# A change to a kernel

A Trainium2 kernel in raw Bass. Each change is traced through the code before it is run; then its result is given, and at the end why.

## The inputs

From the reference program:

~~~python
D_MODEL = 1024
BATCH = 1
SEQ = 512
DEPTH = 2
DEC_BATCH = 8
DEC_SEQ = 4
PAST_LEN = 1024
PAGE_SIZE = 128
N_AB_LAYERS = (DEPTH + 1) // 2
N_C_LAYERS = DEPTH // 2
N_HEADS_A = 8
HEAD_DIM_A = 64
ATTN_W = N_HEADS_A * HEAD_DIM_A
MOBA_BLOCK = 256
MOBA_TOPK = 3
Q_CHUNK = 32
CONV_CH = D_MODEL // 2
CONV_W = 3
IN_AB = 3 * ATTN_W + 3 * CONV_CH
CHUNK_C = 128
N_GROUPS_C = 8
C_WIDTH = D_MODEL
C_GROUP = C_WIDTH // N_GROUPS_C
D_FF = 4 * D_MODEL
EPS = 1e-6
kernel_name = "moba_shortconv_gmlp_hybrid_step"
_drawn_inputs = setup_inputs
def setup_inputs(seed: int = 0) -> dict:
    key = jax.random.key(seed)
    ks = jax.random.split(key, 24)
    n_pages = PAST_LEN // PAGE_SIZE
    n_used = DEC_BATCH * n_pages
    n_pool = n_used + n_used // 4
    page_table = jax.random.permutation(ks[0], n_pool)[:n_used].reshape(DEC_BATCH, n_pages).astype(jnp.int32)
    def nrm(k, shape, scale=1.0):
        return jax.random.normal(k, shape, jnp.float32) * scale
    return {
        "x_prompt": nrm(ks[1], (BATCH, SEQ, D_MODEL)),
        "x_sample": nrm(ks[2], (DEC_BATCH, DEC_SEQ, D_MODEL)),
        "cache_k": nrm(ks[3], (N_AB_LAYERS, n_pool, PAGE_SIZE, N_HEADS_A, HEAD_DIM_A)),
        "cache_v": nrm(ks[4], (N_AB_LAYERS, n_pool, PAGE_SIZE, N_HEADS_A, HEAD_DIM_A)),
        "state_conv": nrm(ks[5], (N_AB_LAYERS, DEC_BATCH, CONV_W - 1, CONV_CH)),
        "page_table": page_table,
        "c_prompt": nrm(ks[6], (BATCH, D_MODEL)),
        "c_sample": nrm(ks[7], (DEC_BATCH, D_MODEL)),
        "norm_g": 1.0 + nrm(ks[8], (DEPTH, 2, D_MODEL), 0.02),
        "w_ada": nrm(ks[9], (DEPTH, D_MODEL, 6 * D_MODEL), D_MODEL ** -0.5),
        "b_ada": nrm(ks[10], (DEPTH, 6 * D_MODEL), 0.02),
        "w_in_ab": nrm(ks[11], (N_AB_LAYERS, D_MODEL, IN_AB), D_MODEL ** -0.5),
        "conv_w": nrm(ks[12], (N_AB_LAYERS, CONV_W, CONV_CH), CONV_W ** -0.5),
        "w_out_ab": nrm(ks[13], (N_AB_LAYERS, ATTN_W + CONV_CH, D_MODEL), (ATTN_W + CONV_CH) ** -0.5),
        "w_in_c": nrm(ks[14], (N_C_LAYERS, D_MODEL, 2 * C_WIDTH), D_MODEL ** -0.5),
        "g_v": 1.0 + nrm(ks[15], (N_C_LAYERS, C_WIDTH), 0.02),
        "w_s": nrm(ks[16], (N_C_LAYERS, N_GROUPS_C, CHUNK_C, CHUNK_C), CHUNK_C ** -0.5),
        "b_s": 1.0 + nrm(ks[17], (N_C_LAYERS, N_GROUPS_C, CHUNK_C), 0.02),
        "w_out_c": nrm(ks[18], (N_C_LAYERS, C_WIDTH, D_MODEL), C_WIDTH ** -0.5),
        "w_ff1": nrm(ks[19], (DEPTH, D_MODEL, D_FF), D_MODEL ** -0.5),
        "w_ff2": nrm(ks[20], (DEPTH, D_FF, D_MODEL), D_FF ** -0.5),
        "g_final": 1.0 + nrm(ks[21], (D_MODEL,), 0.02),
    }
def setup_inputs(seed=0):
    import zlib
    import numpy as np
    out = dict(_drawn_inputs(seed))
    spreads = {}
    factors = {'g_v': 2.883, 'b_s': 7.503, 'g_final': 2.733}
    for name, (base, spread) in spreads.items():
        noise = np.random.default_rng([zlib.crc32(name.encode()), seed]).standard_normal(out[name].shape)
        drawn = base * np.exp(spread * noise) if base else spread * noise
        out[name] = __import__('jax').numpy.asarray(drawn.astype(out[name].dtype))
    for name, factor in factors.items():
        out[name] = (out[name] * factor).astype(out[name].dtype)
    return out
~~~

## The kernel

This version passes the check below. Parts that the changes do not touch are left out, as marked.

~~~python
import concourse.bass as bass
from concourse import mybir
from contextlib import ExitStack
import numpy as np
D = 1024
KC = D // 128
NH, HD = 8, 64
SEQ = 512
NB, NT = 8, 4
PAGE, NPAGES = 128, 8
PAST = PAGE * NPAGES
POOL_PAGES = 80
NTOK = SEQ + NB * NT
# ... lines 14 to 22 left out
def trunk_kernel(nc, a, out):
# ... lines 24 to 29 left out
    def place(name, shape, dt=f32, at=None):
        size = 4 * int(np.prod(shape[1:]))
        if at is None:
            at = top[0]
            top[0] += (size + 31) // 32 * 32
        return nc.alloc_sbuf_tensor_at(name, shape, dt, offset=at)
    raw = place("raw_panels", [128, 2, KC, 256])
    w_hi = place("w_hi", [128, WSLOTS, KC, 128], f32r)
    w_lo = place("w_lo", [128, WSLOTS, KC, 128], f32r)
# ... lines 39 to 45 stand in the diff
    pT = place("pT", [128, 2, 8, 128], at=A0)
    o_tmp = place("o_tmp", [128, 512], at=A0 + 8192)
    v_own = place("v_own", [16, 2, 512], at=A0 + 10240)
    k_tok = place("k_tok", [128, 4, 512], at=A0)
    C0 = A0 + 8192
    u_pad = place("u_pad", [128, 2 + SEQ], at=C0)
    u_smp = place("u_smp", [128, NB, 6], at=C0 + 2080)
    acc_cv = place("acc_cv", [128, NTOK], at=C0 + 2304)
    t_cv = place("t_cv", [128, NTOK], at=C0 + 4480)
    gv_row = place("gv_row", [128, D], at=A0)
    bs_row = place("bs_row", [128, 8, 128], at=A0 + 4096)
    ws_T = place("ws_T", [128, 8, 128], at=A0 + 8192)
# ... lines 58 to 60 left out
    B0 = top[0]
# ... lines 62 to 69 left out
    x_tok = place("x_tok", [128, 4, D], at=B0)
    xs_tok = place("xs_tok", [32, D], at=B0 + 16384)
# ... lines 72 to 78 left out
    ident = place("ident", [128, 128])
    ones = place("ones", [128, 128])
# ... lines 81 to 85 left out
    rep4 = place("rep4", [4, 32])
    blk_mask = place("blk_mask", [32, 32])
    tri = place("tri", [128, 128])
    vec_rows = place("vec_rows", [128, 128], at=B0 + 24576)
# ... lines 90 to 96 stand in the diff
    adaT = place("adaT", [128, 96, 9])
    amod = place("amod", [128, KC, 9])
    eps_t = place("eps", [128, 1])
    past_off = place("past_off", [128, 4])
    slope_row = place("slope_row", [128, 1])
    cv_state = place("cv_state", [128, 4, 18])
# ... lines 103 to 108 stand in the diff
    hf = place("hf", [128, 2, NTOK], at=S0 + 4352)
    lnt = place("lnt", [128, NTOK], at=S0 + 8704)
    rstd = place("rstd", [128, NTOK], at=S0 + 10880)
    uu = place("uu", [128, 2, NTOK], at=S0 + 13056)
    rel = place("rel", [128, 2, NTOK], at=S0)
    ffv = place("ffv", [128, NTOK], at=S0 + 4352)
    ada_sb = place("ada_sb", [128, 512], at=S0 + 17408)
    ssq = place("ssq", [128, NTOK], at=S0 + 19456)
    t_up = place("t_up", [128, 2, NTOK], at=S0 + 21632)
    kv_ring = place("kv_ring", [128, 8, 512], at=S0)
    s_sb = place("s_sb", [128, PAST + 16], at=S0 + 16384)
    q_bd = place("q_bd", [128, 2, 4, 128], at=S0 + 20544)
    pT_own = place("pT_own", [16, 2, 128], at=S0 + 24640)
    o2 = place("o2", [128, 2, HD], at=S0 + 25664)
    sm = place("sm", [128, 2, 32], at=S0 + 26176)
# ... lines 124 to 139 left out
    with ctx:
        G = [ctx.enter_context(nc.psum_tensor(f"gemm{i}", [128, 1024], f32)) for i in range(2)]
        XA = ctx.enter_context(nc.psum_tensor("aux_ps", [128, 2, 512], f32))
        ST = ctx.enter_context(nc.psum_tensor("stat_ps", [128, 2, 512], f32))
        AP, TP = XA[:, 0, :], XA[:, 1, :]
        def sem(name):
            return ctx.enter_context(nc.semaphore(name))
        raw_in = [sem("raw_in0"), sem("raw_in1")]
        hi_done, lo_done = sem("hi_done"), sem("lo_done")
        unit_done = sem("unit_done")
        psum_free = sem("psum_free")
        res_tmp, relu_r, relu_hi, hid_rdy = sem("res_tmp"), sem("relu_r"), sem("relu_hi"), sem("hid_rdy")
        up_t, up_ff, v_t, gt_t = sem("up_scaled"), sem("up_squared"), sem("v_scaled"), sem("gate_scaled")
        ada0_in = [sem(f"ada0_in{k}") for k in range(KC)]
        ada_in = [sem("ada_in0"), sem("ada_in1")]
        ada_used, ada_copied, ada_tp, ada_T = sem("ada_used"), sem("ada_copied"), sem("ada_tp"), sem("ada_T")
# ... lines 156 to 165 stand in the diff
        y_out = sem("y_out")
        tma_pe, tma_ev = sem("tma_pe"), sem("tma_ev")
        tmb_pe, tmb_ev = sem("tmb_pe"), sem("tmb_ev")
        st_in, gm_in, ws_in = sem("st_in"), sem("gm_in"), sem("ws_in")
        pg_in = [sem(f"pg_in{i}") for i in range(8)]
        page_free = sem("page_free")
        qz, q_rdy, kt_act, kt_dve, s_pe = sem("q_zero"), sem("q_rdy"), sem("kt_act"), sem("kt_dve"), sem("s_pe")
        sd = [sem("s_dve0"), sem("s_dve1")]
        s_exp, p_pe, p_act, o_pe, o2_pe = sem("s_exp"), sem("p_pe"), sem("p_act"), sem("o_pe"), sem("o2_pe")
        own_pe, own_sb = sem("own_pe"), sem("own_sb")
        a_s, a_max, a_nrm, a_exp, a_tp, a_ev, a_ev2, a_o, a_out, mix_hi, mix_rdy = (sem(n) for n in (
            "att_scores", "att_maxima", "att_normalised", "att_exp", "att_tp", "att_ev", "att_ev_dve", "att_o", "att_out", "mix_hi", "mix_rdy"))
        cv, cv_pe, cv_ev = sem("conv_pool"), sem("conv_pe"), sem("conv_ev")
        w_pe, w_dve, v_pe, v_act, v_dve, g_pe, g_s, g_hi, g_lo = (sem(n) for n in (
# ... lines 180 to 190 left out
        SHIFT = [0, 24, 48, 72]
# ... lines 192 to 194 left out
        def per_row(rows):
            return rows.unsqueeze(2).broadcast_to([128, NB, NT])
# ... lines 197 to 199 left out
        VB = [XA[:, :, :], ST[:, :, :]]
# ... lines 201 to 205 left out
        STALL = ST[:, :, :].rearrange("p a n -> p (a n)")[:, 512 - T0W:512 - T0W + NTOK]
        KTB = [BANKS[2], BANKS[3]]
        TMB = [BANKS[2], BANKS[3], ST[:, 0, :], ST[:, 1, :]] * 2
# ... lines 209 to 213 left out
        def k_pos(g, n):
            return 32 * g + n + (4 if g and n >= 24 else 0)
        def v_pos(g, n):
            return 96 + n if g else (56 + n if n < 4 else 64 + n)
# ... lines 218 to 224 stand in the diff
        def mix_src(c):
            return ab[:, c, :] if c < 4 else ab[:, 8 + c, :]
        block = ctx.enter_context(nc.Block())
        @block.sync
        def _(sp):
            sp.dma_start(c_rows[0:1, :], a["c_prompt"]).then_inc(c_in, 16)
            sp.dma_start(c_rows[1:9, :], a["c_sample"]).then_inc(c_in, 16)
            sp.dma_start(ident[:, :], a["k_ident"]).then_inc(c_in, 16)
            for tt in range(4):
                sp.dma_start(x_tok[:, tt, :], a["x_prompt"][0, 128 * tt:128 * tt + 128, :]).then_inc(x_in, 16)
            sp.dma_start(xs_tok[:, :], a["x_sample"].rearrange("b t n -> (b t) n")).then_inc(x_in, 16)
            sp.dma_start(vec_rows[0:96, :], a["b_ada"].rearrange("l (c n) -> (l c) n", n=128)).then_inc(vec_in, 16)
            sp.dma_start(vec_rows[96:128, :], a["norm_g"].rearrange("l s (c n) -> (l s c) n", n=128)).then_inc(vec_in, 16)
            sp.dma_start(vec_rows2[:, :], a["conv_w"].rearrange("l w (c n) -> (l w c) n", n=128)).then_inc(vec_in, 16)
            def load_panel(p, slot, src, wait=True):
                if wait:
                    sp.wait_ge(lo_done, 2 * p - 2)
                sp.dma_start(raw[:, slot, :, :], src).then_inc(raw_in[slot], 16)
            def two_panels(p, view, col, rows=None):
                for s in range(2):
# ... lines 245 to 251 stand in the diff
                             (slope_row, "k_slope_row"), (rep4, "k_rep4"), (blk_mask, "k_blk_mask"), (tri, "k_tri"),
                             (pages_ix, "page_order")):
                sp.dma_start(dst[:, :], a[src]).then_inc(const_in, 16)
            AB_PANEL = [0, 256, 512, 768, 1024, 1280, 2048, 2304, 2560, 2816, 1536, 1792]
            def ab_panel(p):
                load_panel(p, p % 2, panel["in_ab"][:, :, AB_PANEL[p]:AB_PANEL[p] + 256])
            def load_pages(cache, m0, n, pos):
                _, page = nc.values_load_multi_w_load_instructions(pages_ix[0:1, m0:m0 + n], engines=(mybir.EngineType.SP,),
                                                                   min_val=0, max_val=POOL_PAGES - 1)
                for i in range(n):
                    sp.wait_ge(page_free, pos + i + 1)
                    sp.dma_start(kv_ring[:, (pos + i) % 8, :],
# ... lines 264 to 270 left out
            sp.wait_ge(const_in, 16 * N_CONST)
            sp.wait_ge(norm[0]["h"], KC)
# ... lines 273 to 314 left out
            for tt in range(4):
                sp.wait_ge(fin["y"], tt + 1)
                sp.dma_start(out["y_prompt"][0, 128 * tt:128 * tt + 128, :], y_all[:, tt, :]).then_inc(y_out, 16)
            sp.wait_ge(fin["y"], 5)
            sp.dma_start(out["y_sample"].rearrange("b t n -> (b t) n"), y_all[0:32, 4, :]).then_inc(y_out, 16)
            sp.wait_ge(y_out, 80)
            sp.wait_ge(out_done, 16 * N_STORES)
        @block.gpsimd
        def _(pool):
            def load_parts(c, part):
                pool.wait_ge(ada_used, c - 1)
                pool.dma_start(ada_w[:, c % 2, :].rearrange("p (h n) -> p h n", h=2),
                               ada_half[:, c % 8, part:part + 3:2, :]).then_inc(ada_in[c % 2], 16)
            def load_ada(c, slot, src):
                pool.wait_ge(ada_used, c - 1)
                pool.dma_start(ada_w[:, slot, :], src).then_inc(ada_in[slot], 16)
            ada_half = a["w_ada"][0].rearrange("(k p) (h n) -> p k h n", p=128, n=1024)
            ada_v = [a["w_ada"][l].rearrange("(k p) (g n) -> g p k n", p=128, n=2048) for l in range(2)]
            def add_squares(s, m):
                pool.wait_ge(s["sq"], m + 1)
                if m > 1:
                    pool.wait_ge(s["acc"], m - 1)
                nc.gpsimd.tensor_tensor(ssq[:, :], ssq[:, :], sq[:, m % 2, :], ALU.add).then_inc(s["acc"], 1)
            def norm_apply(nn):
                s = norm[nn]
                base = SHIFT[nn]
                for c in range(KC):
                    pool.wait_ge(s["u"], c + 1)
                    if c >= 2:
# ... lines 344 to 358 stand in the diff
            for c in range(10, 16):
                load_parts(c, 2)
            for g in range(2):
                pool.wait_ge(tma_ev, g + 1)
                pool.dma_start(out["v_sample"][0, 4 * g:4 * g + 4].rearrange("b t h d -> (b t) (h d)"),
                               v_own[:, g, :]).then_inc(out_done, 16)
            for g in range(2):
# ... lines 366 to 432 left out
            pool.wait_ge(ada_used, 48)
            pool.dma_start(ws_raw[:, :, :], a["w_s"][0].rearrange("g t s -> t g s")).then_inc(ws_in, 16)
            pool.dma_start(gv_row[:, :], a["g_v"].broadcast_to([128, D])).then_inc(gm_in, 16)
            pool.dma_start(bs_row[:, :, :].rearrange("p g t -> p (g t)"),
                           a["b_s"].rearrange("l g t -> l (g t)").broadcast_to([128, D])).then_inc(gm_in, 16)
# ... lines 438 to 447 left out
        def _(act):
            A = nc.scalar.activation
            def split_hi(u):
                q, s = u
                act.wait_ge(raw_in[(s // 2) % 2], 16 * q + 16)
                if not (isinstance(q, int) and 4 * q + s < 4):
                    act.wait_ge(unit_done, UD0 + 4 * q + s - 3)
                A(w_hi[:, s, :, :], raw[:, (s // 2) % 2, :, 128 * (s % 2):128 * (s % 2) + 128], ACT.Copy).then_inc(hi_done, 1)
# ... lines 456 to 461 left out
            def copy_out(t, slot, dst, idx):
                act.wait_ge(unit_done, UD0 + t + 1)
                A(dst[:, ds(idx, 1), :], gall[slot].unsqueeze(1), ACT.Copy).then_inc(psum_free, 1)
            def step_relu(q, s, j, m):
# ... lines 466 to 471 left out
                A(hid[:, ds(m, 1), 0, :], rel[:, s % 2, :].unsqueeze(1), ACT.Square).then_inc(relu_hi, 1)
            def step_none(q, s):
                split_hi(ahead(q, s))
            def ada_copy(g, dst=ada_sb):
                act.wait_ge(ada_used, 8 * g + 8)
                act.wait_ge(ada_tp, g)
                A(dst[:, :], AP[:, :], ACT.Copy).then_inc(ada_copied, 1)
            def square(s, m):
                if m == 0:
                    A(ssq[:, :], x[:, m, :], ACT.Square).then_inc(s["sq"], 1)
                    return
                if m >= 3:
                    act.wait_ge(s["acc"], m - 2)
                A(sq[:, m % 2, :], x[:, m, :], ACT.Square).then_inc(s["sq"], 1)
            def norm_rstd(s, dst=rstd):
                act.wait_ge(s["st"], 1)
                A(lnt[:, :], STALL, ACT.Ln, bias=eps_t[:, 0:1], scale=1.0 / D).then_inc(s["rs"], 1)
                act.wait_ge(s["rs"], 1)
                A(dst[:, :], lnt[:, :], ACT.Exp, scale=-0.5).then_inc(s["rs"], 1)
            def y_hi(s, c):
                act.wait_ge(s["y"], 2 * c + 2)
                A(hn[:, c, 0, 0:NTOK], uu[:, c % 2, :], ACT.Copy).then_inc(s["yh"], 1)
            def shift_hi(nn, T, groups):
                act.wait_ge(ada_T, groups)
                act.wait_ge(unit_done, UD0 + T)
                A(hn[:, :, 0, NTOK:NTOK + NROW], adaT[:, SHIFT[nn]:SHIFT[nn] + KC, :], ACT.Copy)
                A(hn[:, :, 0, NTOK + NROW:NTOK + NROW + 1], adaT[:, SHIFT[nn]:SHIFT[nn] + KC, 0:1],
                  ACT.Copy).then_inc(norm[nn]["sh"], 1)
# ... lines 500 to 517 left out
            def early_relu(q, s, j, m, n):
# ... lines 519 to 521 left out
                A(rel[:, s % 2, 0:SEQ], t_up[:, s % 2, 0:SEQ], ACT.Relu, bias=b_col[:, s % 2, 0:1])
                A(rel[:, s % 2, SEQ:], t_up[:, s % 2, SEQ:], ACT.Relu).then_inc(relu_r, 1)
                act.wait_ge(relu_r, j + 1)
                A(hid[:, ds(m, 1), 0, :], rel[:, s % 2, :].unsqueeze(1), ACT.Square).then_inc(relu_hi, 1)
            def apply_chunk(nn, c):
                s = norm[nn]
                sh = SHIFT[nn]
                act.wait_ge(s["u"], c + 1)
                if c >= 2:
                    act.wait_ge(s["h"], c - 1)
# ... lines 532 to 561 stand in the diff
                return t if t < 12 else (t + 4 if t < 20 else t - 8)
            def k_even(g, n):
                act.wait_ge(page_free, 8 + k_pos(g, n) + 1)
                if n % 8 == 0 and (g or n):
                    act.wait_ge(s_pe, 4 * g + n // 8)
                b, pg = n // 2 % 4, n % 2
                A(kT[:, :, b, 128 * pg:128 * pg + 128], KTB[0].rearrange("p (r n) -> p r n", r=4), ACT.Copy).then_inc(kt_act, 1)
            def exp_sample(g):
                act.wait_ge(sd[g], SD_EXP)
                A(s_sb[:, :], s_sb[:, :], ACT.Exp, bias=sm[:, g, 9:10], scale=SCALE, accum_out=sm[:, g, 10:11]).then_inc(s_exp, 1)
            def p_copy(g, i):
                act.wait_ge(p_pe, 3 * g + i + 1)
                if i < 2:
                    A(pT[:, g, 4 * i:4 * i + 4, :], TP.rearrange("p (j n) -> p j n", j=4), ACT.Copy).then_inc(p_act, 1)
                else:
                    A(pT_own[:, g, :], TP[0:16, 0:128], ACT.Copy).then_inc(p_act, 1)
# ... lines 578 to 592 left out
            for i in range(4):
                act.wait_ge(tma_pe, i + 1)
                dst = v_own if i < 2 else k_own
                A(dst[:, i % 2, :], TP[0:16, :], ACT.Copy).then_inc(tma_ev, 1)
# ... lines 597 to 601 left out
            for t in range(13, 18):
                if t == 17:
                    act.wait_ge(cv_pe, 1)
                    A(st_T[:, :, :].rearrange("p c r -> p (c r)"), TP[:, 0:64], ACT.Copy).then_inc(cv_ev, 1)
# ... lines 606 to 609 left out
            for i in range(8):
                act.wait_ge(tmb_pe, i + 1)
                dst = k_tok if i < 4 else v_tok
                A(dst[:, i % 4, :], TMB[i], ACT.Copy).then_inc(tmb_ev, 1)
            def exps(h):
                act.wait_ge(a_max, MAX_STEPS * (h + 1))
                for i in range(4):
                    sl = P[:, h % 2, QOFF[i]:QOFF[i] + 128 * (i + 1)]
                    A(sl, sl, ACT.Exp, bias=pm[:, h % 2, 4 + i:5 + i], scale=SCALE,
                      accum_out=pm[:, h % 2, 8 + i:9 + i]).then_inc(a_exp, 1)
            def mix(n0, n1):
                for c in MIX[n0:n1]:
# ... lines 622 to 625 left out
                    A(mix_hi_t[:, c, :], mix_src(c), ACT.Copy).then_inc(mix_hi, 1)
# ... lines 627 to 654 left out
            def token_chunk(c):
# ... lines 656 to 660 left out
                for tt in range(5):
                    m = 128 if tt < 4 else 32
                    src = VB[c % 2][:, 0, 128 * tt:128 * tt + 128] if tt < 4 else VB[c % 2][0:32, 1, 0:128]
# ... lines 664 to 711 left out
            def v_rms(tt):
# ... lines 713 to 716 left out
                A(junk[0:m, :], VB[tt % 2][0:m, :, :].rearrange("p a n -> p (a n)"), ACT.Square,
                  accum_out=vst[0:m, 0, tt:tt + 1]).then_inc(v_act, 1)
# ... lines 719 to 721 left out
                A(vst[0:m, 2, tt:tt + 1], vst[0:m, 1, tt:tt + 1], ACT.Exp, scale=-0.5).then_inc(v_act, 1)
# ... lines 723 to 727 left out
            for m in range(8):
# ... lines 729 to 731 left out
                A(hid[:, m, 0, :], gated[:, :], ACT.Copy).then_inc(g_hi, 1)
# ... lines 733 to 736 left out
            act.wait_ge(fin["rs"], 1)
            A(fin_r[:, 1, :], fin_r[:, 0, :], ACT.Ln, bias=eps_t[:, 0:1]).then_inc(fin["rs"], 1)
            act.wait_ge(fin["rs"], 2)
            A(fin_r[:, 2, :], fin_r[:, 1, :], ACT.Exp, scale=-0.5).then_inc(fin["rs"], 1)
        @block.vector
        def _(dve):
            V = nc.vector
            def split_lo(u):
                q, s = u
                dve.wait_ge(hi_done, 4 * q + s + 1)
                V.tensor_tensor(w_lo[:, s, :, :], raw[:, (s // 2) % 2, :, 128 * (s % 2):128 * (s % 2) + 128],
                                w_hi[:, s, :, :].bitcast(f32), ALU.subtract).then_inc(lo_done, 1)
# ... lines 749 to 752 left out
            def step_relu(q, s, j, m):
# ... lines 754 to 757 left out
                V.scalar_tensor_tensor(ffv[:, :], gall[s % 2], 0.0, rel[:, s % 2, :],
                                       ALU.max, ALU.mult).then_inc(psum_free, 1)
# ... lines 760 to 763 left out
            def step_resid(q, s, r, m, gate, last=False, between=None):
# ... lines 765 to 771 left out
                V.tensor_tensor(bt(rtmp[:, :]), bt(gs[s % 2]),
                                per_row(adaT[:, ds(gate + m, 1), 1:9].rearrange("p a r -> p (a r)")), ALU.mult).then_inc(res_tmp, 1)
                xp = x[:, ds(m, 1), 0:SEQ].rearrange("p a n -> p (a n)")
                V.scalar_tensor_tensor(xp, gp[s % 2], adaT[:, ds(gate + m, 1), 0:1].rearrange("p a r -> p (a r)"), xp,
                                       ALU.mult, ALU.add).then_inc(res_tmp, 1)
                dve.wait_ge(res_tmp, 2 * r + 1)
                xs = x[:, ds(m, 1), SEQ:].rearrange("p a n -> p (a n)")
                V.tensor_tensor(xs, xs, rtmp[:, :], ALU.add).then_inc(psum_free, 1)
            def ada_turn(g):
                dve.wait_ge(ada_tp, g + 1)
                for m in range(4):
                    ins = V.tensor_tensor(
                        adaT[:, ds(16 * g, 16), :].rearrange("p (j m) r -> p j m r", m=4)[:, :, m, :],
                        TP[:, 128 * m:128 * m + 128].rearrange("p (j r) -> p j r", j=4)[:, :, 0:9],
                        vec[:, ds(16 * g, 16)].rearrange("p (j m) -> p j m", m=4)[:, :, m].unsqueeze(2).broadcast_to([128, 4, 9]),
                        ALU.add)
                ins.then_inc(ada_T, 1)
            def norm_mod(nn, groups):
                s = norm[nn]
                base = SHIFT[nn]
                dve.wait_ge(ada_T, groups)
                V.scalar_tensor_tensor(amod[:, :, :], adaT[:, base + 8:base + 16, :], 1.0,
                                       vec[:, 96 + 8 * nn:104 + 8 * nn].unsqueeze(2).broadcast_to([128, KC, 9]),
                                       ALU.add, ALU.mult).then_inc(s["mod"], 1)
                dve.wait_ge(s["mod"], 1)
            def front(nn, c):
# ... lines 798 to 804 stand in the diff
                dve.wait_ge(s["hi"], c + 1)
                V.tensor_tensor(hn[:, c, 1, 0:NTOK], hf[:, c % 2, :], hn[:, c, 0, 0:NTOK].bitcast(f32),
                                ALU.subtract).then_inc(s["h"], 1)
            def turn_parts(g, bases):
                dve.wait_ge(ada_tp, g + 1)
                for m in range(4):
                    for half, base in enumerate(bases):
                        ins = V.tensor_tensor(
                            adaT[:, base:base + 8, :].rearrange("p (j m) r -> p j m r", m=4)[:, :, m, :],
                            TP[:, 128 * m:128 * m + 128].rearrange("p (j r) -> p j r", j=4)[:, 2 * half:2 * half + 2, 0:9],
# ... lines 815 to 830 stand in the diff
                    dve.wait_ge(s["yh"], c - 1)
                dve.wait_ge(psum_free, 2 + t + 1)
                V.tensor_scalar(uu[:, c % 2, 0:SEQ], x[:, c, 0:SEQ], amod[:, c, 0:1], None, ALU.mult).then_inc(s["y"], 1)
                V.tensor_tensor(bt(uu[:, c % 2, SEQ:]), bt(x[:, c, SEQ:]), per_row(amod[:, c, 1:9]), ALU.mult).then_inc(s["y"], 1)
            def y_back(nn, c):
                s = norm[nn]
                dve.wait_ge(s["yh"], c + 1)
                V.tensor_tensor(hn[:, c, 1, 0:NTOK], uu[:, c % 2, :], hn[:, c, 0, 0:NTOK].bitcast(f32),
                                ALU.subtract).then_inc(s["yl"], 1)
            def resid_and_y(T, nn, groups, r0, gate):
                s = norm[nn]
# ... lines 842 to 859 left out
            def early_relu(q, s, j, m, n):
# ... lines 861 to 865 left out
                V.tensor_tensor(t_up[:, s % 2, :], gall[s % 2], rstd[:, :], ALU.mult).then_inc(up_t, 1)
                V.tensor_copy(b_col[:, s % 2, :], gb[s % 2]).then_inc(up_t, 1)
                dve.wait_ge(up_t, 3 * n + 2)
                V.tensor_tensor(bt(t_up[:, s % 2, SEQ:]), bt(t_up[:, s % 2, SEQ:]), per_row(b_col[:, s % 2, 1:9]),
                                ALU.add).then_inc(up_t, 1)
                dve.sem_inc(psum_free, 1)
                dve.wait_ge(relu_r, j + 1)
                V.tensor_tensor(ffv[:, :], rel[:, s % 2, :], rel[:, s % 2, :], ALU.mult).then_inc(up_ff, 1)
                dve.wait_ge(up_ff, n + 1)
                dve.wait_ge(relu_hi, j + 1)
                V.tensor_tensor(hid[:, ds(m, 1), 1, :], ffv[:, :].unsqueeze(1),
                                hid[:, ds(m, 1), 0, :].bitcast(f32), ALU.subtract).then_inc(hid_rdy, 1)
# ... lines 878 to 900 stand in the diff
            dve.wait_ge(psum_free, 2 + 4)
            dve.wait_ge(qz, 1)
            for g in range(2):
                for hh in range(2):
                    rows = slice(64 * hh, 64 * hh + 64)
                    qd = q_bd[rows, g, :, :].rearrange("p r (b h t) -> p r b h t", b=4, h=8)
                    for pr in range(4):
                        ins = V.tensor_scalar(qd[:, pr, :, 2 * pr + hh, :],
                                              ab[rows, pr, SEQ + 16 * g:SEQ + 16 * g + 16].rearrange("p (b t) -> p b t", t=NT),
                                              1.0, None, ALU.mult)
# ... lines 911 to 949 left out
            def block_maxima(g):
                for blk in range(4):
                    cols = s_sb[:, 256 * blk:256 * blk + 256]
                    did(g, V.tensor_tensor_reduce(out=cols, in0=cols, in1=sm[:, g, 20 + blk:21 + blk].broadcast_to([128, 256]),
                                                  scale=1.0, scalar=-3e38, op0=ALU.add, op1=ALU.max,
                                                  accum_out=sm[:, g, 24 + blk:25 + blk]))
# ... lines 956 to 973 left out
            def place_o(g):
                dve.wait_ge(o2_pe, g + 1)
                for hh in range(2):
                    rows = slice(64 * hh, 64 * hh + 64)
                    src = TP[rows, 0:128].rearrange("p (b h t) -> p b h t", b=4, h=8)
# ... lines 979 to 1016 left out
            def maxima(h):
# ... lines 1018 to 1026 left out
                for i in range(4):
                    w = 128 * (i + 1)
                    V.tensor_tensor_reduce(
                        out=P[:, hp, QOFF[i]:QOFF[i] + w], in0=SCB[i], in1=dist_h[:, 384 - 128 * i:512],
                        scale=1.0, scalar=-3e38, op0=ALU.add, op1=ALU.max, accum_out=pm[:, hp, i:i + 1]).then_inc(a_max, 1)
# ... lines 1032 to 1183 left out
            V.tensor_reduce(fin_r[:, 0, :], fin_ss[:, :, :].rearrange("p c t -> p t c"), AX.X, ALU.add).then_inc(fin["rs"], 1)
# ... lines 1185 to 1191 left out
        def _(pe):
            mm, tr = nc.tensor.matmul, nc.tensor.transpose
            def of(buf):
                return lambda k, part, c0, n: buf[:, k, part, c0:c0 + n]
# ... lines 1196 to 1216 left out
            def pair(q, rhs, wait_k, korder=range(KC)):
                t = 4 * q
                pe.wait_ge(lo_done, t + 2)
                pe.wait_ge(psum_free, t + 2)
                for n, k in enumerate(korder):
                    wait_k(n)
                    for s in range(2):
                        products(t + s, s, s, k, rhs, n == 0, n == KC - 1)
            def ada_chunk(g, k, first=False):
                pe.wait_ge(ada_in[k % 2], 64 * (g - 1) + 16 * (k // 2) + 16)
                if k == 0:
                    pe.wait_ge(ada_copied, g)
# ... lines 1229 to 1231 left out
                ins.then_inc(ada_used, 1)
            def ada_turn(g, src=ada_sb):
                pe.wait_ge(ada_copied, g + 1)
                pe.wait_ge(ada_T, g)
                for m in range(4):
                    ins = tr(TP[:, 128 * m:128 * m + 128], src[:, 128 * m:128 * m + 128], ident[:, :])
                ins.then_inc(ada_tp, 1)
# ... lines 1239 to 1247 left out
            def norm_stats(s):
                pe.wait_ge(s["acc"], 6)
                pe.wait_ge(s["sq"], 7)
                for out, cols in zip(STB, (slice(0, T0W), slice(T0W, NTOK))):
                    mm(out, ones[:, :], ssq[:, cols], start=True, stop=False)
                pe.wait_ge(s["sq"], 8)
                for out, cols in zip(STB, (slice(0, T0W), slice(T0W, NTOK))):
                    ins = mm(out, ones[:, :], sq[:, 1, cols], start=False, stop=True)
                ins.then_inc(s["st"], 1)
# ... lines 1257 to 1260 left out
            pe.wait_ge(c_in, 48)
            for k in range(KC):
                ins = tr(AP[:, 9 * k:9 * k + 9], c_rows[:, 128 * k:128 * k + 128], ident[0:9, 0:9])
            ins.then_inc(pe_c, 1)
            pe.wait_ge(x_in, 80)
# ... lines 1266 to 1292 stand in the diff
                before = (32 * g + n) // 2
                if before:
                    pe.wait_ge(kt_dve if n % 2 else kt_act, before)
                for pr in range(4):
                    ins = tr(KTB[n % 2][:, 128 * pr:128 * pr + 128], kv_ring[:, pos % 8, 128 * pr:128 * pr + 128], ident[:, :])
# ... lines 1298 to 1309 left out
            def own_scores():
                pe.wait_ge(psum_free, 2 + 8)
                pe.wait_ge(ada_copied, 2)
# ... lines 1313 to 1317 left out
            def p_turn(g, i):
                if i == 0:
                    pe.wait_ge(sd[g], SD_P)
                    pe.wait_ge(tma_ev, 4) if g else pe.wait_ge(ada_T, 2)
# ... lines 1322 to 1329 left out
            def v_quad(g, j):
# ... lines 1331 to 1336 left out
                for b in range(4):
                    mm(AP[32 * b:32 * b + 32, :], pT[:, g, j, 32 * b:32 * b + 32], kv_ring[:, v_pos(g, 4 * j + b) % 8, :],
                       start=(j == 0), stop=False, skip_group_check=True).then_inc(page_free, 1)
            def own_values(g):
                mm(AP, pT_own[:, g, :], v_own[:, g, :], start=False, stop=True, skip_group_check=True).then_inc(o_pe, 1)
            def turn_o(g):
                pe.wait_ge(sd[g], SD_O2)
                tr(TP[:, 0:128], o2[:, :, :].rearrange("p a d -> p (a d)"), ident[:, :]).then_inc(o2_pe, 1)
            def own_turn(i):
                c0, g = (8, i) if i < 2 else (4, i - 2)
                pe.wait_ge(tma_ev, i) if i else pe.wait_ge(psum_free, 2 + 12)
# ... lines 1348 to 1354 stand in the diff
            ada_chunk(1, 2)
            ada_chunk(1, 3)
            unit(0, 3, of(hn))
            ada_chunk(1, 4)
            ada_chunk(1, 5)
            pe.wait_ge(psum_free, 2 + 4)
            def page_unit(t):
                g, quarter = (t - 4) // 4, t % 4
                def between(k):
                    if k == 0:
                        k_page(g, 8 * quarter)
                    if k < 7:
                        k_page(g, 8 * quarter + k + 1)
                    if t == 9 and 4 <= k < 7:
                        p_turn(0, k - 4)
# ... lines 1370 to 1535 left out
            def v_turn(tt):
# ... lines 1537 to 1541 left out
                for ch in range(KC):
                    m = 128 if tt < 4 else 32
                    src = tok(v_T, ch, tt) if tt < 4 else v_T[:, ch, SEQ:]
# ... lines 1545 to 1620 left out
~~~

## The check

Each version is built for the chip and then run in the instruction-level simulator with its race detector on. The run must end, and the outputs must be finite and agree with the reference within bounds. A version can fail by a data race, a semaphore race, a deadlock, NaN or inf, wrong values, a read of memory that it has not written, or a refusal by the build. The simulator fills memory that was never written with NaN and refuses most reads of bytes that still belong to an earlier tile.

## Change 1, to the kernel above

~~~diff
--- before.py
+++ after.py
@@ -39,7 +39,7 @@
     x = place("x_resid", [128, KC, NTOK])
     H0 = top[0]
     hn = place("h_split", [128, KC, 2, NX], f32r)
-    ada_h = place("ada_early_h", [128, 4, 2048], at=H0)
+    ada_1 = place("ada_first", [128, KC, 1024], at=H0)
     y_all = place("y_tok", [128, 5, D], at=H0)
     A0 = top[0]
     ada_w = place("ada_w", [128, 2, 2048])
@@ -90,7 +90,8 @@
     vec_rows2 = place("vec_rows2", [12, 128], at=B0 + 25088)
     vec = place("vec", [128, 140])
     pages_ix = place("pages_ix", [1, 128], i32)
-    ada_b = place("ada_early_b", [128, 2, 2048], at=B0 + 26624)
+    ada_2a = place("ada_second_a", [128, 4, 1024], at=A0)
+    ada_2b = place("ada_second_b", [128, 4, 1024], at=B0 + 26624)
     c_rows = place("c_rows", [9, D], at=B0 + 20480)
     cT = place("cT", [128, KC, 32])
     b_col = place("b_col", [128, 2, NROW])
@@ -103,6 +104,9 @@
     st_T = place("st_T", [128, 4, 16])
     rtmp = place("rtmp", [128, 32])
     S0 = top[0]
+    x_junk = place("x_junk", [128, D], at=S0)
+    x_ss = place("x_ss", [128, 3, 5], at=S0 + 22208)
+    x_diag = place("x_diag", [128, 5, 128], at=S0 + 22272)
     c_exp = place("c_exp", [128, KC, 9], at=S0 + 21632)
     c_tr = place("c_tr", [128, KC, 9], at=S0 + 21920)
     sq = place("sq", [128, 2, NTOK], at=S0)
@@ -156,10 +160,12 @@
         c_in, vec_in, const_in, x_in = sem("c_in"), sem("vec_in"), sem("const_in"), sem("x_in")
         pe_c, pe_vec, act_c, dve_c, dve_init, dve_vec = (sem("pe_c"), sem("pe_vec"), sem("act_c"), sem("dve_c"),
                                                         sem("dve_init"), sem("dve_vec"))
-        pe_x, x_cp, x_cs = sem("pe_x"), sem("x_cp"), sem("x_cs")
-        APPLY = ("u", "s1", "s2", "hf", "hi", "h")
+        pe_x, x_cp, x_sq, x_rs, x_dg = sem("pe_x"), sem("x_cp"), sem("x_squares"), sem("x_rms"), sem("x_diag")
+        half_pe, half_cp, half_tp, half_T = sem("half_pe"), sem("half_copied"), sem("half_turned"), sem("half_T")
+        APPLY = ("u", "sm", "hf", "hi", "h")
         EARLY = ("y", "yh", "yl", "sh", "sl")
-        NORM_KEYS = [("mod", "sq", "acc", "st", "rs") + k for k in (APPLY, APPLY + EARLY, EARLY, APPLY + EARLY)]
+        NORM_KEYS = [("mod", "st", "rs") + APPLY]
+        NORM_KEYS += [("mod", "sq", "acc", "st", "rs") + k for k in (APPLY + EARLY, EARLY, APPLY + EARLY)]
         norm = [{k: sem(f"norm{n}_{k}") for k in keys} for n, keys in enumerate(NORM_KEYS)]
         fin = {k: sem(f"fin_{k}") for k in ("zero", "g", "tp", "sq", "rs", "y")}
         out_done = sem("out_done")
@@ -218,7 +224,7 @@
         CV_STEPS = 14
         N_STORES = 2 + 2 + 4 + 4 + 2 + 1
         N_CONST = 12
-        ADA0 = [ada_w[:, 0, :], ada_w[:, 1, :]] + [ada_h[:, i, :] for i in range(4)] + [ada_b[:, i, :] for i in range(2)]
+        ADA0 = [[ada_1[:, k, :] for k in range(KC)], [ada_2a[:, k, :] for k in range(4)] + [ada_2b[:, k, :] for k in range(4)]]
         KV_OUT = 4
         MIX = [0, 1, 4, 2, 5, 6, 7, 3]
         LO_AT = [4, 5, 6, 7, 0, 1, 2, 3]
@@ -245,7 +251,7 @@
                     src = view[:, :, ds(col + 256 * s, 256)] if rows is None else view[:, ds(rows, KC), ds(col + 256 * s, 256)]
                     load_panel(p + s, s, src)
             load_panel(0, 0, panel["in_ab"][:, :, 0:256], wait=False)
-            sp.wait_ge(ada0_in[6], 16)
+            sp.wait_ge(ada0_in[3], 32)
             load_panel(1, 1, panel["in_ab"][:, :, 256:512], wait=False)
             for dst, src in ((dist, "k_dist"), (head_mask, "k_head_mask"), (own_bias, "k_own_bias"), (slopes, "k_slopes"),
                              (rank4, "k_rank4"), (k_row, "k_row"), (past_off, "k_past_off"),
@@ -344,15 +350,16 @@
                         pool.wait_ge(s["h"], c - 1)
                         pool.wait_ge(s["hi"], c - 1)
                     nc.gpsimd.tensor_tensor(bt(hf[:, c % 2, SEQ:]), bt(uu[:, c % 2, SEQ:]),
-                                            per_row(amod[:, c, 1:9]), ALU.mult).then_inc(s["s1"], 1)
-                    pool.wait_ge(s["s1"], c + 1)
+                                            per_row(amod[:, c, 1:9]), ALU.mult).then_inc(s["sm"], 1)
+                    pool.wait_ge(s["sm"], 2 * c + 1)
                     nc.gpsimd.tensor_tensor(bt(hf[:, c % 2, SEQ:]), bt(hf[:, c % 2, SEQ:]),
-                                            per_row(adaT[:, base + c, 1:9]), ALU.add).then_inc(s["s2"], 1)
+                                            per_row(adaT[:, base + c, 1:9]), ALU.add).then_inc(s["sm"], 1)
             pool.wait_ge(c_in, 48)
-            for k in range(KC):
-                pool.dma_start(ADA0[k], ada_v[0][0, :, k, :]).then_inc(ada0_in[k], 16)
-            for m in range(1, 7):
-                add_squares(norm[0], m)
+            ada_col = a["w_ada"][0].rearrange("(k p) (s h n) -> p k s h n", p=128, h=2, n=512)
+            for half in range(2):
+                for k in range(KC):
+                    pool.dma_start(ADA0[half][k].rearrange("p (s n) -> p s n", s=2),
+                                   ada_col[:, k, 0:2, half, :]).then_inc(ada0_in[k], 16)
             for c in (8, 9):
                 load_parts(c, 2)
             norm_apply(0)
@@ -532,30 +539,37 @@
                 A(hf[:, c % 2, 0:SEQ], uu[:, c % 2, 0:SEQ], ACT.Identity,
                   bias=adaT[:, sh + c, 0:1], scale=amod[:, c, 0:1]).then_inc(s["hf"], 1)
                 act.wait_ge(s["hf"], c + 1)
-                act.wait_ge(s["s2"], c + 1)
+                act.wait_ge(s["sm"], 2 * c + 2)
                 A(hn[:, c, 0, 0:NTOK], hf[:, c % 2, :], ACT.Copy).then_inc(s["hi"], 1)
-            def norm_apply(nn, between=None):
-                for c in range(KC):
-                    apply_chunk(nn, c)
-                    if between and c == 5:
-                        between()
             act.preload_act_table_set("natural_log_exp_and_others")
             act.wait_ge(pe_c, 1)
-            act.wait_ge(dve_init, 3)
+            act.wait_ge(dve_init, 4)
             A(c_exp[:, :, :], AP[:, 0:72].rearrange("p (k r) -> p k r", r=9), ACT.Exp, scale=-1.0).then_inc(act_c, 1)
             A(c_tr[:, :, :], AP[:, 0:72].rearrange("p (k r) -> p k r", r=9), ACT.Copy).then_inc(act_c, 1)
-            for c in range(KC):
-                act.wait_ge(pe_x, c + 1)
-                A(x[:, c, SEQ:], G[c % 2][:, 512:544], ACT.Copy).then_inc(x_cs, 1)
-            for c in range(KC):
-                act.wait_ge(x_cp, c + 1)
-                act.wait_ge(x_cs, c + 1)
-                square(norm[0], c)
+            act.wait_ge(x_in, 80)
+            for tt in range(5):
+                m, src = (128, x_tok[:, tt, :]) if tt < 4 else (32, xs_tok[:, :])
+                if tt:
+                    act.wait_ge(x_sq, tt)
+                A(x_junk[0:m, :], src, ACT.Square, accum_out=x_ss[0:m, 0, tt:tt + 1]).then_inc(x_sq, 1)
+            act.wait_ge(x_sq, 5)
+            A(x_ss[:, 1, :], x_ss[:, 0, :], ACT.Ln, bias=eps_t[:, 0:1], scale=1.0 / D).then_inc(x_rs, 1)
+            act.wait_ge(x_rs, 1)
+            A(x_ss[:, 2, :], x_ss[:, 1, :], ACT.Exp, scale=-0.5).then_inc(x_rs, 1)
             split_hi((0, 0))
             split_hi((0, 1))
-            norm_rstd(norm[0])
-            ada_copy(0)
-            norm_apply(0, lambda: split_hi((0, 2)))
+            act.wait_ge(norm[0]["st"], 1)
+            A(rstd[:, 0:SEQ], ST[:, 0, :], ACT.Copy).then_inc(norm[0]["rs"], 1)
+            A(rstd[:, SEQ:], ST[:, 1, 0:32], ACT.Copy).then_inc(norm[0]["rs"], 1)
+            act.wait_ge(half_pe, 1)
+            A(ada_sb[:, 0:256], AP[:, 0:256], ACT.Copy).then_inc(half_cp, 1)
+            for c in range(4):
+                apply_chunk(0, c)
+            act.wait_ge(ada_used, 8)
+            A(ada_sb[:, 256:512], AP[:, 256:512], ACT.Copy).then_inc(ada_copied, 1)
+            split_hi((0, 2))
+            for c in range(4, KC):
+                apply_chunk(0, c)
             for t in range(4):
                 step_copy(t // 4, t % 4, t)
             def idx_of(t):
@@ -798,7 +812,7 @@
                 s = norm[nn]
                 if c >= 2:
                     dve.wait_ge(s["hf"], c - 1)
-                    dve.wait_ge(s["s1"], c - 1)
+                    dve.wait_ge(s["sm"], 2 * c - 3)
                 V.tensor_tensor(uu[:, c % 2, :], x[:, c, :], rstd[:, :], ALU.mult).then_inc(s["u"], 1)
             def back(nn, c):
                 s = norm[nn]
@@ -815,16 +829,6 @@
                             vec[:, base:base + 8].rearrange("p (j m) -> p j m", m=4)[:, :, m].unsqueeze(2).broadcast_to([128, 2, 9]),
                             ALU.add)
                 ins.then_inc(ada_T, 1)
-            def norm_apply(nn, groups, between=None):
-                norm_mod(nn, groups)
-                dve.wait_ge(norm[nn]["rs"], 2)
-                front(nn, 0)
-                for c in range(KC):
-                    if between and c == 6:
-                        between()
-                    if c + 1 < KC:
-                        front(nn, c + 1)
-                    back(nn, c)
             def y_front(nn, c, t):
                 s = norm[nn]
                 if c >= 2:
@@ -878,23 +882,59 @@
             V.memset(cT[:, :, :], 0.0).then_inc(dve_init, 1)
             V.memset(ones[:, :], 1.0).then_inc(dve_init, 1)
             V.memset(eps_t[:, :], EPS).then_inc(dve_init, 1)
+            V.memset(x_ss[:, 0, :], 1.0).then_inc(dve_init, 1)
             dve.wait_ge(act_c, 2)
             V.tensor_scalar(c_exp[:, :, :], c_exp[:, :, :], 1.0, None, ALU.add).then_inc(dve_c, 1)
             dve.wait_ge(dve_c, 1)
             V.reciprocal(c_exp[:, :, :], c_exp[:, :, :]).then_inc(dve_c, 1)
             dve.wait_ge(dve_c, 2)
-            dve.wait_ge(dve_init, 3)
+            dve.wait_ge(dve_init, 4)
             V.tensor_tensor(cT[:, :, 0:9], c_tr[:, :, :], c_exp[:, :, :], ALU.mult).then_inc(dve_c, 1)
             for c in range(KC):
                 dve.wait_ge(pe_x, c + 1)
-                V.tensor_copy(x[:, c, 0:SEQ], G[c % 2][:, 0:SEQ]).then_inc(x_cp, 1)
+                V.tensor_copy(x[:, c, :], G[c % 2][:, 0:NTOK]).then_inc(x_cp, 1)
+                if c == 4:
+                    dve.wait_ge(c_in, 48)
+                    dve.wait_ge(x_rs, 2)
+                    for tt in range(5):
+                        V.tensor_scalar(x_diag[:, tt, :], ident[:, :], x_ss[:, 2, tt:tt + 1], None, ALU.mult).then_inc(x_dg, 1)
             dve.wait_ge(pe_vec, 1)
             V.tensor_copy(vec[:, :], TP[:, 0:140]).then_inc(dve_vec, 1)
             split_lo((0, 0))
             split_lo((0, 1))
             dve.wait_ge(dve_vec, 1)
-            ada_turn(0)
-            norm_apply(0, 1, lambda: split_lo((0, 2)))
+            def half_turn(half):
+                dve.wait_ge(half_tp, 1) if half == 0 else dve.wait_ge(ada_tp, 1)
+                for m in range(2):
+                    for part in range(2):
+                        base = 8 * part + 4 * half
+                        ins = V.tensor_tensor(
+                            adaT[:, base:base + 4, :].rearrange("p (j m) r -> p j m r", m=2)[:, :, m, :],
+                            TP[:, 256 * half + 128 * m:256 * half + 128 * m + 128]
+                            .rearrange("p (j r) -> p j r", j=4)[:, 2 * part:2 * part + 2, 0:9],
+                            vec[:, base:base + 4].rearrange("p (j m) -> p j m", m=2)[:, :, m].unsqueeze(2).broadcast_to([128, 2, 9]),
+                            ALU.add)
+                ins.then_inc(ada_T if half else half_T, 1)
+                dve.wait_ge(ada_T if half else half_T, 1)
+                c0 = 4 * half
+                V.scalar_tensor_tensor(amod[:, c0:c0 + 4, :], adaT[:, 8 + c0:12 + c0, :], 1.0,
+                                       vec[:, 96 + c0:100 + c0].unsqueeze(2).broadcast_to([128, 4, 9]),
+                                       ALU.add, ALU.mult).then_inc(norm[0]["mod"], 1)
+                dve.wait_ge(norm[0]["mod"], half + 1)
+            half_turn(0)
+            dve.wait_ge(norm[0]["rs"], 2)
+            front(0, 0)
+            for c in range(4):
+                if c + 1 < 4:
+                    front(0, c + 1)
+                back(0, c)
+            half_turn(1)
+            split_lo((0, 2))
+            front(0, 4)
+            for c in range(4, KC):
+                if c + 1 < KC:
+                    front(0, c + 1)
+                back(0, c)
             V.memset(q_bd[:, :, :, :], 0.0).then_inc(qz, 1)
             for t in range(4):
                 step_copy(t // 4, t % 4)
@@ -1266,27 +1306,44 @@
             for c in range(KC):
                 if c >= 2:
                     pe.wait_ge(x_cp, c - 1)
-                    pe.wait_ge(x_cs, c - 1)
                 for tt in range(4):
                     tr(G[c % 2][:, 128 * tt:128 * tt + 128], x_tok[:, tt, 128 * c:128 * c + 128], ident[:, :])
                 tr(G[c % 2][:, 512:544], xs_tok[:, 128 * c:128 * c + 128], ident[0:32, 0:32]).then_inc(pe_x, 1)
             pe.wait_ge(vec_in, 48)
             tr(TP[:, 0:128], vec_rows[:, :], ident[:, :])
             tr(TP[:, 128:140], vec_rows2[:, :], ident[0:12, 0:12]).then_inc(pe_vec, 1)
-            pe.wait_ge(dve_init, 3)
+            pe.wait_ge(dve_init, 4)
+            pe.wait_ge(x_dg, 5)
+            for tt in range(4):
+                mm(ST[:, 0, 128 * tt:128 * tt + 128], ones[:, :], x_diag[:, tt, :], start=True, stop=True)
+            mm(ST[:, 1, 0:32], ones[0:32, :], x_diag[0:32, 4, 0:32], start=True, stop=True).then_inc(norm[0]["st"], 1)
             pe.wait_ge(dve_c, 3)
-            for k in range(KC):
-                pe.wait_ge(ada0_in[k], 16)
-                for j in range(4):
-                    ins = mm(AP[32 * j:32 * j + 32, :], cT[:, k, :], ADA0[k][:, 512 * j:512 * j + 512],
-                             start=(k == 0), stop=(k == KC - 1))
-                ins.then_inc(ada_used, 1)
-                if k == 4:
-                    norm_stats(norm[0])
-            pe.wait_ge(dve_vec, 1)
-            ada_turn(0)
-            def from_norm(n):
-                return lambda k: pe.wait_ge(norm[n]["h"], k + 1)
+            def half_products(half):
+                if half:
+                    pe.wait_ge(half_cp, 1)
+                for k in range(KC):
+                    pe.wait_ge(ada0_in[k], 16 * half + 16)
+                    for j in range(4):
+                        ins = mm(AP[32 * j:32 * j + 32, 256 * half:256 * half + 256], cT[:, k, :],
+                                 ADA0[half][k][:, 256 * j:256 * j + 256], start=(k == 0), stop=(k == KC - 1))
+                    if half:
+                        ins.then_inc(ada_used, 1)
+                if half == 0:
+                    ins.then_inc(half_pe, 1)
+            def half_turn(half):
+                pe.wait_ge(ada_copied, 1) if half else pe.wait_ge(half_cp, 1)
+                pe.wait_ge(half_T, 1) if half else pe.wait_ge(dve_vec, 1)
+                for m in range(2):
+                    ins = tr(TP[:, 256 * half + 128 * m:256 * half + 128 * m + 128],
+                             ada_sb[:, 256 * half + 128 * m:256 * half + 128 * m + 128], ident[:, :])
+                ins.then_inc(ada_tp if half else half_tp, 1)
+            half_products(0)
+            half_turn(0)
+            def first_rows(n):
+                if n == 4:
+                    half_products(1)
+                    half_turn(1)
+                pe.wait_ge(norm[0]["h"], n + 1)
             def k_page(g, n):
                 pos = k_pos(g, n)
                 pe.wait_ge(pg_in[pos % 8], 16 * (pos // 8) + 16)
@@ -1348,7 +1405,7 @@
                 for ch in range(4):
                     ins = tr(TP[0:16, 128 * ch:128 * ch + 128], ab[:, c0 + ch, SEQ + 16 * g:SEQ + 16 * g + 16], ident[:, :])
                 ins.then_inc(tma_pe, 1)
-            pair(0, of(hn), from_norm(0))
+            pair(0, of(hn), first_rows)
             ada_chunk(1, 0)
             ada_chunk(1, 1)
             unit(0, 2, of(hn))
~~~

### Trace

1. Hunks in order.
 - `ada_1` (8×1024 floats) at H0 replaces `ada_h`.
 - `ada_2a` at A0 and `ada_2b` at B0+26624 replace `ada_b`.
 - `x_junk`, `x_ss` and `x_diag` are added in the S0 scratch area.
 - Semaphores: `x_sq`, `x_rs`, `x_dg`, four `half_*`; norm 0 loses `sq` and `acc`; `s1`/`s2` merge into `sm`.
 - `ADA0` becomes two lists of eight.
 - SP waits `ada0_in[3]` at 32.
 - Pool: `sm` counts two per chunk, sixteen half DMAs, no `add_squares` for norm 0.
 - ACT: sums of squares by token, `rstd` copied from ST, `ada_sb` copied in halves, chunks in two groups of four.
 - DVE: `x_ss` memset, full-width x copy, `x_diag`, `half_turn`, split `front`/`back`.
 - PE: diagonal matmuls into ST, `half_products`, `half_turn`, `first_rows` inside `pair(0, ...)`.

2. Do the new weight buffers fit? `ada_1` takes 8·1024·4 = 32768 bytes. `hn` has 8·2·NX·4 bytes, and NX is at least 553 from the slices used (NTOK = 544 plus nine rows), so at least 35392. `ada_2a` takes 16384, the size of `ada_w`; `ada_2b` takes 16384, the size of the old `ada_b`. Nothing grows.

3. Can `hn` overwrite weights still in use? The first write is the ACT Copy in `apply_chunk(0, 0)`. ACT first executes `act.wait_ge(half_pe, 1)`, and `half_pe` is on the last matmul of half 0. TensorE matmuls complete in program order, so all reads of `ada_1` are done.

4. Scratch bytes relative to S0: `x_junk` 0–4096, `c_exp` 21632–21920, `c_tr` 21920–22208, `x_ss` 22208–22268, `x_diag` 22272–24832. They are disjoint. `q_bd` (20544–24640) covers part of `x_diag`; its memset comes after DVE has waited `rs` at 2, and that follows ACT's wait on `st`, set by the last diagonal matmul. That order holds.

5. Is `x_ss` defined where Ln reads all 128 rows? For tt = 4 only 32 rows are written. `V.memset(x_ss[:, 0, :], 1.0)` supplies the rest, and ACT waits `dve_init` at 4 first. Row 1 is read after `x_rs` 1, row 2 by DVE after `x_rs` 2. No NaN comes from here.

6. Does the DVE wait on `x_rs` inside its x copy loop stall? At c = 4 it needs ACT, whose path to `x_rs` 2 uses only `pe_c`, `dve_init`, `x_in` and its own `x_sq` and `x_rs`. None of these needs x chunk 5. The loop goes on.

7. Diagonal matmuls: `ones.T @ x_diag` puts each token's 1/rms in all partitions, with columns 128·tt in ST bank 0 and 0:32 in bank 1. Each has start and stop set, and nothing accumulates afterwards, so a cleared bit for the previous columns does not matter. ACT copies both after `st`.

8. `ada0_in[k]` now receives two DMAs, 16 each, with no wait between their issues. PE waits `16 * half + 16`, thus 16 for half 0. Could the second DMA's increments help meet it? The Trainium skill's DMA page states that two DMAs in flight sharing a semaphore can fill one another's count, because up to 16 engines finish independently. So 16 does not by itself prove that half 0's rows landed. This is a genuine weakness. The Pool queue issues the half-1 copy of k only after seven other copies, so whether increments actually mix depends on timing. It is kept as a possible fault.

9. PSUM: half 0 uses AP columns 0:256. `half_products(1)` waits `half_cp` 1 before writing columns 256:512, so ACT's read of the same bank has finished. `half_turn(1)` waits `half_T` 1 before writing TP, so DVE's read has finished. In the other direction, ACT waits `ada_used` 8 before copying the second half.

10. Who increments `ada_used` now? Before, PE did so eight times before `pair(0, ...)` and needed no norm output. Now the increment sits under `if half:` and `half_products(1)` is called only by `first_rows(4)`. `pair` calls `wait_k(n)` for n = 0, 1, 2, 3 first, and each executes `pe.wait_ge(norm[0]["h"], n + 1)`. So the first `ada_used` increment requires `h` ≥ 4. Later `ada_chunk` increments come after `pair` on the same PE queue.

11. Who waits on `ada_used` early? Pool. After the sixteen DMAs it runs `for c in (8, 9): load_parts(c, 2)` and only then `norm_apply(0)`. `load_parts(8, 2)` begins with `pool.wait_ge(ada_used, 7)`, `load_parts(9, 2)` with 8. Pool's stream stands at value 0 of `ada_used`, and no `norm_apply(0)` instruction follows until it passes.

12. Can `h` reach 1 without Pool? `h` is incremented by DVE in `back(0, 0)` after `dve.wait_ge(s["hi"], c + 1)`, that is `hi` ≥ 1. `hi` 1 is the ACT Copy after `act.wait_ge(s["sm"], 2 * c + 2)`, that is `sm` ≥ 2. The prints of `sm` increments are the two `tensor_tensor` calls in Pool's `norm_apply`, each with `.then_inc(s["sm"], 1)`. Norm 0's `sm` is its own semaphore, so no other norm can feed it.

13. Run by hand: DVE does `half_turn(0)`, then `front(0, 0)` (`u` = 1) and `front(0, 1)` (`u` = 2), then waits in `back(0, 0)` for `hi` 1. ACT writes the prompt columns of `hf`, then waits `sm` 2 with the value 0. PE has finished `half_turn(0)` and waits `h` 1 at n = 0. Pool waits `ada_used` 7 with the value 0. Pool needs PE, PE needs DVE, DVE needs ACT, ACT needs Pool. The cycle is closed, whatever the timing.

14. Remaining places: `split_hi((0, 2))` needs raw slot 1, whose load waits `ada0_in[3]` at 32, which the unconditional DMAs supply. `load_parts` into A0 would reuse `ada_2a` k = 0, 1 after seven consumed chunks and k = 2, 3 after eight, which is safe for the bytes. Neither point breaks the cycle.

15. Weighing. The shared `ada0_in[k]` is met earlier, at PE's first weight wait, but harm there needs mixed increments or a detector that objects to them. The four-engine cycle holds on every schedule: Pool's weight prefetch sits ahead of `norm_apply(0)` and waits on products that were moved behind the normalised rows. The forecast is a hang at the first chunk of norm 0, with a semaphore-race report on `ada0_in` as the main alternative.

Verdict before the run: it deadlocks (chance of passing: 2 in 100).

### Result

The version failed with a semaphore race.

~~~text
SemaphoreRace: PE (I-7263) waits for semaphore $114 ada0_in0 >= 16, which can be met by Pool (I-2447) (incremented it to 16) and also by Pool (I-2455) (incremented it to 32): on hardware the wait may pass after either.
~~~

## Trying a fix

Step 8 found it: PE's half-0 wait for `ada0_in0` at 16 can count increments of either Pool copy, I-2447 or I-2455. The second issue must follow the first's completion, for every k. Steps 10 to 13's cycle also needs `norm_apply(0)` before the prefetches.

~~~diff
--- before.py
+++ after.py
@@ -359,9 +359,11 @@
             for half in range(2):
                 for k in range(KC):
+                    if half:
+                        pool.wait_ge(ada0_in[k], 16)
                     pool.dma_start(ADA0[half][k].rearrange("p (s n) -> p s n", s=2),
                                    ada_col[:, k, 0:2, half, :]).then_inc(ada0_in[k], 16)
+            norm_apply(0)
             for c in (8, 9):
                 load_parts(c, 2)
-            norm_apply(0)
             for c in range(10, 16):
                 load_parts(c, 2)
~~~

Each second increment now follows the sixteen that PE counts, so 16 proves half 0 and 32 proves both. No semaphore or buffer is added. Pool feeds `sm` before waiting on `ada_used`, which opens the four-engine cycle; `ada_chunk(1, 0)` comes after `pair(0, ...)`, so the later prefetch blocks nothing. The remaining risk is an overlap of the longer-lived `ada_2b` with a left-out buffer, or another fault hidden by the early stop. Chance of passing: 83 in 100.

The patched version passed the check.

The pass confirms that both edits together suffice; neither was tested alone, and the patched version was not run on a chip. The patch cures the race. "must follow" is too strong: separate semaphores per half would do. Opening the cycle needs only Pool's part of the first four chunks before `load_parts(8, 2)`, not all of `norm_apply(0)`. Given up: overlap of the two copies of one `k`, and issue of the prefetches before Pool's part of chunks 4 to 7.

## Why change 1 failed

An increment that a wait did not count is safe when ordered after the wait, or after the increments that it counted; the second copy's was ordered after neither. Before the change each `ada0_in[k]` had one copy, so 16 was its whole count. A chip could be harmed (not run): the Trainium skill's DMA page says two copies in flight on one semaphore can fill each other's count, so PE could multiply by rows that have not landed.

The trace in hindsight. Step 8 found the exact lines and page, then kept them as "a possible fault" because "whether increments actually mix depends on timing". Step 15 ranked them below the hang since harm "needs mixed increments or a detector that objects to them". Timing does not decide the report: the message shows that it is enough that either increment can meet the wait. Nothing in print orders the two copies, so that fault is there on every schedule. PE meets this wait in `half_products(0)`, before the `pe.wait_ge(norm[0]["h"], n + 1)` on which step 13's hang depends.

Steps 10 to 13 hold as code: Pool's `pool.wait_ge(ada_used, c - 1)` precedes `norm_apply(0)`, while `ada_used` rises only after `h` reaches 4. The failing run stopped at the race, so the hang itself was not seen. The patched version does not have it: it calls `norm_apply(0)` before `load_parts(8, 2)`.

To carry over. When a change puts a second DMA on a semaphore, check that each wait asks for the full count of all DMAs that may be in flight on it, or that the uncounted DMA is issued after the wait or after the counted DMAs have completed. Otherwise a partial threshold is a race, whichever copy usually finishes first.
